# A change to a kernel

A Trainium2 kernel in raw Bass. Each change is traced through the code before it is run; then its result is given, and at the end why.

## The inputs

From the reference program:

~~~python
D_MODEL = 1024
BATCH = 1
SEQ = 512
DEPTH = 2
GRID_W = 64
CTX_LEN = 256
N_EVEN = (DEPTH + 1) // 2
N_ODD = DEPTH // 2
RMS_EPS = 1e-6
POOL_WIDTH = D_MODEL // 2
POOL_WINDOWS = (2, 4, 8, 16)
POOL_GROUP = POOL_WIDTH // len(POOL_WINDOWS)
HG_WIDTH = D_MODEL // 2
HG_HEAD_DIM = 128
HG_HEADS = HG_WIDTH // HG_HEAD_DIM
HG_CHUNK = 64
AB_IN = POOL_WIDTH + 5 * HG_WIDTH
AB_MIX = POOL_WIDTH + HG_WIDTH
ATT_HEAD_DIM = 128
ATT_HEADS = D_MODEL // ATT_HEAD_DIM
ATT_KV_HEADS = 2
ATT_GROUP = ATT_HEADS // ATT_KV_HEADS
ATT_IN = (ATT_HEADS + 2 * ATT_KV_HEADS) * ATT_HEAD_DIM
Q_BLOCK = 128
ROPE_THETA = 10000.0
FFN_HIDDEN = ((8 * D_MODEL + 3 * 256 - 1) // (3 * 256)) * 256
F32 = jnp.float32
N_A_LAYERS = DEPTH // 2
N_B_LAYERS = DEPTH - N_A_LAYERS
GATED_NORM_EPS = 1e-5
SSM_EXPAND = 2
SSM_D_INNER = SSM_EXPAND * D_MODEL
SSM_HEAD_DIM = 64
SSM_N_HEADS = SSM_D_INNER // SSM_HEAD_DIM
SSM_N_GROUPS = 8
SSM_D_STATE = 128
SSM_CONV = 4
SSM_CHUNK = 128
FFN_DIM = 2816
def setup_inputs(seed=0):
    out = dict(first_inputs(seed))
    for name, value in second_inputs(seed + 1).items():
        if name != "x":
            out[name + "_2"] = value
    return out
def setup_inputs(seed=0):
    import zlib
    import numpy as np
    out = dict(_drawn_inputs(seed))
    spreads = {}
    factors = {'norm_g': 2.796,
     'hg_lower': 8.0,
     'hg_onorm_g': 8.0,
     'att_qnorm_g': 8.0,
     'att_knorm_g': 8.0,
     'a_norm_2': 4.427,
     'ssm_conv_b_2': 4.906,
     'ssm_d_2': 200.0,
     'ssm_norm_2': 6.759,
     'kv_norm_2': 8.0,
     'b_norm_2': 8.0,
     'ffn_norm_2': 6.104}
    for name, (base, spread) in spreads.items():
        noise = np.random.default_rng([zlib.crc32(name.encode()), seed]).standard_normal(out[name].shape)
        drawn = base * np.exp(spread * noise) if base else spread * noise
        out[name] = __import__('jax').numpy.asarray(drawn.astype(out[name].dtype))
    for name, factor in factors.items():
        out[name] = (out[name] * factor).astype(out[name].dtype)
    return out
~~~

## The kernel

This version passes the check below. Parts that the changes do not touch are left out, as marked.

~~~python
import numpy as np
import concourse.bass as bass
from concourse import mybir
from contextlib import ExitStack
P = 128
D = 1024
ND = D // P
TL, TC = 512, 256
TA = TL + TC
HID = 2816
NH = HID // P
EPS = 1e-6
GEPS = 1e-5
RAW, SPL = 4, 2
KC = 11
# ... lines 16 to 19 left out
LEVELS = (1, 2, 4, 8, 16, 32, 64)
DI = 2048
NG = 8
NSH = 32
SCALE = float(P) ** -0.5
NEG = -1e30
VEC = {}
# ... lines 27 to 33 stand in the diff
CST = {}
_n = 0
# ... lines 36 to 41 left out
LN_EXP = "natural_log_exp_and_others"
def upto(taken, n, seed=0):
    return taken[0], taken[1] + n + seed
class Counts:
    def __init__(self, make):
        self.make, self.sems, self.at = make, {}, {}
    def take(self, name, n):
        if name not in self.sems:
            self.sems[name], self.at[name] = self.make(name), 0
# ... lines 51 to 57 stand in the diff
    ctx = ExitStack()
    with ctx:
# ... lines 60 to 69 left out
        K = 1024
# ... lines 71 to 80 left out
        vec = seq("vec", [P, NVEC])
        ones = seq("ones", [P, P])
        ident = seq("ident", [P, P])
        ssd_mask = seq("ssd_mask", [P, P])
        mods = [seq(f"mods{l}", [P, 2, 48]) for l in range(2)]
        gains = [seq(f"gains{l}", [P, 2, 4, ND]) for l in range(2)]
        epsv = seq("epsv", [P, 4])
        small = seq("small", [P, 64])
        rstd = seq("rstd", [P, TL])
        o_xc = o
        xc = seq("xc", [P, ND, TC])
        A0 = o
        two = [ctx.enter_context(nc.psum_tensor(f"two{i}", [P, 1024], f32)) for i in range(4)]
        ps = [two[i // 2][:, 512 * (i % 2):512 * (i % 2) + 512] for i in range(8)]
        def V(name, i=0, n=1):
            a, w = VEC[name]
            return vec[:, a + i:a + i + n]
# ... lines 98 to 100 left out
        def arena(name, shape, off, dt=f32):
            return at(name, shape, A0 + off, dt)
# ... lines 103 to 109 left out
        wk = [arena(f"wk{i}", [P, TL], 120 * K + 2 * K * i) for i in range(4)]
        c_hi = arena("c_hi", [P, ND, TC], 32 * K, f32r)
        c_lo = arena("c_lo", [P, ND, TC], 40 * K, f32r)
        cnt = Counts(lambda n: ctx.enter_context(nc.semaphore(n)))
# ... lines 114 to 118 left out
        const_in = cnt.take("const_in", 0)[0]
# ... lines 120 to 124 left out
        def astep(ins):
            steps["act"] += 1
            ins.then_inc(act_step, 1)
            nc.scalar.wait_ge(act_step, steps["act"])
        def vstep(ins):
            steps["dve"] += 1
            ins.then_inc(dve_step, 1)
            nc.vector.wait_ge(dve_step, steps["dve"])
        sent = {}
        def sig(eng, ins, taken, n=1):
            sent[taken] = sent.get(taken, 0) + n
            ins.then_inc(taken[0], n)
            eng.wait_ge(*upto(taken, sent[taken]))
        progress = {"chunk": 0, "tile": 0, "phase_in": 0}
        phases = []
        class Phase:
            def __init__(self):
                phases.append(self)
            def sp(self, sp): pass
            def pool(self, pool): pass
            def act(self, act): pass
            def dve(self, dve): pass
            def pe(self, pe): pass
# ... lines 148 to 150 left out
        class Side:
# ... lines 152 to 154 left out
            def act(self, act, i, q): pass
            def dve(self, dve, i, q): pass
# ... lines 157 to 169 stand in the diff
                self.per = RAW // parts
# ... lines 171 to 206 left out
            def pe(self, pe):
# ... lines 208 to 210 left out
                def first_pair():
                    pe.wait_ge(split_done, RAW + self.chunk0 + SPL)
                    lat = (self.rhs, lambda n: ps[self.bank(n)][:, 0:self.t])
                    sides = [lat, (self.ctx_rhs, self.ctx_out)] if self.ctx_rhs is not None and not self.ctx_from else [lat]
# ... lines 215 to 221 stand in the diff
                                last = nc.tensor.matmul(out_(n), w_lo[n][:, k], hi, start=False, stop=k == self.kt - 1)
                                if k == self.kt - 1 and rhs is sides[-1][0]:
                                    last.then_inc(chunk_done, 1)
                def turn(i, a):
# ... lines 226 to 228 left out
                    for n in range(SPL if head else 0, self.per):
                        bank = self.bank(n)
# ... lines 231 to 275 left out
            def out(self, n):
                return ps[self.bank(n)][:, 0:self.t]
            def ctx_out(self, n):
                return ps[4 + n][:, 0:TC]
# ... lines 280 to 282 left out
        class OutGemm(Phase):
# ... lines 284 to 289 left out
                self.chunk0, self.tile0 = progress["chunk"], progress["tile"]
# ... lines 291 to 301 left out
            def out(self, t):
                return ps[self.banks[t % len(self.banks)]][:, 0:self.t]
            def ctx_out(self, t):
                return ps[self.ctx_banks[t % len(self.ctx_banks)]][:, 0:TC]
# ... lines 306 to 355 left out
            def act(self, act):
                for t in range(ND):
                    self.tail.act(self, act, t)
                    self.side.act(act, t, 0)
                self.tail.act_end(act)
            def dve(self, dve):
                for t in range(ND):
# ... lines 363 to 427 stand in the diff
                    if k < ND:
                        nc.vector.scalar_tensor_tensor(wk[k % 2][:], y[:, k], self.gain(k), rstd[:], ALU.mult, ALU.mult).then_inc(self.scaled[0], 1)
                    if k >= 1:
                        dve.wait_ge(*upto(self.scaled, k))
# ... lines 432 to 483 stand in the diff
                super().__init__()
# ... lines 485 to 490 left out
            def act(self, act):
# ... lines 492 to 499 left out
                astep(nc.scalar.activation(self.dst[:, 0:self.t], ps[6][:, 0:self.t], ACT.Ln, scale=1.0 / self.count,
                                           bias=epsv[:, self.eps:self.eps + 1]))
                sig(nc.scalar, nc.scalar.activation(self.dst[:, 0:self.t], self.dst[:, 0:self.t], ACT.Exp, scale=-0.5), self.rstd_ready)
            def pe(self, pe):
                for k in range(self.nt):
                    pe.wait_ge(self.sq_ready[0], self.sq_ready[1] + k + 1)
# ... lines 506 to 513 stand in the diff
                self.done = (self.lo_ready[0], self.lo_ready[1] + nt)
            def tile_ready(self, k):
                return (self.lo_ready[0], self.lo_ready[1] + k + 1)
            def dve(self, dve):
                dve.wait_ge(*self.rms.done)
                if self.gate:
# ... lines 520 to 526 stand in the diff
                        dve.wait_ge(self.hi_ready[0], self.hi_ready[1] + q + 1)
                        src, hi = wk[q % 2][:, 0:self.t], self.hi(q).bitcast(f32)
                        if self.shift:
                            ins = nc.vector.scalar_tensor_tensor(self.lo(q), src, self.shift(q), hi, ALU.add, ALU.subtract)
                        else:
                            ins = nc.vector.tensor_tensor(self.lo(q), src, hi, ALU.subtract)
                        sig(nc.vector, ins, self.lo_ready)
            def act(self, act):
                for k in range(self.nt):
                    act.wait_ge(self.scaled[0], self.scaled[1] + k + 1)
                    bias = self.shift(k) if self.shift else 0.0
                    sig(nc.scalar, nc.scalar.activation(self.hi(k), wk[k % 2][:, 0:self.t], ACT.Identity, bias=bias), self.hi_ready)
        class Residual(Phase):
            def __init__(self, xt, yt, nt, t, gain, rms, gate=None):
                super().__init__()
                self.x, self.y, self.nt, self.t, self.gain, self.rms, self.gate = xt, yt, nt, t, gain, rms, gate
                self.scaled, self.added = cnt.take("y_scaled", nt), cnt.take("x_added", nt)
# ... lines 544 to 559 left out
        ada_used = cnt.take("ada_used", 0)[0]
        ada_in = [cnt.take(f"ada_in{i}", 0)[0] for i in range(2)]
        class AdaBufs:
            def __init__(self, name, off):
                self.raw = [arena(f"{name}_raw{i}", [P, D], off + 4 * K * i) for i in range(2)]
                self.c = arena(f"{name}_c", [P, 2, D], off + 8 * K)
                self.junk = [arena(f"{name}_junk{i}", [P, D], off + (16 + 4 * i) * K) for i in range(2)]
        class AdaC(Phase):
            def __init__(self, bufs, gate):
                super().__init__()
                self.bufs, self.gate = bufs, gate
                self.c_in, self.c_ready = cnt.take("c_in", 32), cnt.take("c_ready", 1)
            def sp(self, sp):
                if self.gate:
                    sp.wait_ge(*self.gate)
                for v in range(2):
                    sp.dma_start(self.bufs.c[:, v], cvec[v:v + 1, :].to_broadcast([P, D])).then_inc(self.c_in[0], 16)
            def act(self, act):
                act.wait_ge(*upto(self.c_in, 32))
                sig(nc.scalar, nc.scalar.activation(self.bufs.c[:, :], self.bufs.c[:, :], ACT.Silu), self.c_ready)
            def dve(self, dve):
# ... lines 581 to 587 stand in the diff
            def chunk(self, dve, n, pairs, j):
                dve.wait_ge(ada_in[j], 16 * (pairs + 1))
# ... lines 590 to 603 stand in the diff
                        self.rows.chunk(dve, self.first + self.per * i + q, (self.rows.m0 + self.first) // 2 + (self.per // 2) * i + q // 2, q % 2)
# ... lines 605 to 607 left out
        class RowsSide(Side):
# ... lines 609 to 650 left out
            def dve(self, dve, i, q):
                for p in (3 * i, 3 * i + 1) if q == 0 else (3 * i + 2,):
                    for j in range(2 if p < 24 else 0):
# ... lines 654 to 657 left out
                        nc.vector.scalar_tensor_tensor(row_junk[:], raw[:], 1.0, two[2][:], ALU.mult, ALU.mult,
                                                       accum_out=mods[1][:, 0, n:n + 1]).then_inc(self.used[0], 1)
                        nc.vector.scalar_tensor_tensor(raw[:], raw[:], 1.0, two[3][:], ALU.mult, ALU.mult,
                                                       accum_out=mods[1][:, 1, n:n + 1]).then_inc(self.used[0], 1)
# ... lines 662 to 667 stand in the diff
                self.sq, self.sum, self.c_rstd = cnt.take("cn_sq", 1), cnt.take("cn_sum", 1), cnt.take("c_rstd", 1)
                self.scaled, self.hi, self.lo = cnt.take("cn_scaled", ND), cnt.take("cn_hi", ND), cnt.take("cn_lo", ND)
                self.done = upto(self.lo, ND)
            def act(self, act, t, q):
# ... lines 672 to 674 left out
                if t == 1:
                    act.wait_ge(*upto(self.sum, 1))
                    astep(nc.scalar.activation(rstd_c[:], ps[1][:, 0:TC], ACT.Ln, bias=epsv[:, 0:1]))
                    nc.scalar.activation(rstd_c[:], rstd_c[:], ACT.Exp, scale=-0.5).then_inc(self.c_rstd[0], 1)
# ... lines 679 to 685 stand in the diff
                    for k in range(ND):
                        last = nc.tensor.matmul(ps[1][:, 0:TC], ones[:], ch_sq[:, k], start=k == 0, stop=k == ND - 1)
                    last.then_inc(self.sum[0], 1)
            def dve(self, dve, t, q):
                if t == 2:
# ... lines 691 to 700 stand in the diff
                self.scaled, self.added = cnt.take("y_scaled", ND), cnt.take("x_added", ND)
                self.done = upto(self.added, ND)
            def dve_first(self, dve):
                dve.wait_ge(*self.tail.done)
                for k in range(ND + 1):
                    if k < ND:
                        nc.vector.scalar_tensor_tensor(wk[2 + k % 2][:], y[:, k], self.gain(k), rstd[:], ALU.mult, ALU.mult).then_inc(self.scaled[0], 1)
# ... lines 708 to 725 stand in the diff
                self.layer, self.a, self.b, self.gates, self.gate = layer, a, b, gates, gate
# ... lines 727 to 732 left out
                    vstep(nc.vector.tensor_tensor(mods[l][:, v, a:b], mods[l][:, v, a:b], V("ada_b", 48 * l + a, b - a), ALU.add))
# ... lines 734 to 745 left out
        f_ready = cnt.take("hg_f", 2 * HEADS)
# ... lines 747 to 753 stand in the diff
                nc.scalar.activation(dst[:, LAT], g.out(n), funcs[n])
                nc.scalar.activation(dst[:, CTX], g.ctx_out(n), funcs[n]).then_inc(mm_free, 1)
# ... lines 756 to 766 left out
            def __init__(self):
                super().__init__()
                self.val = loaded(2)
                self.diff, self.lb = cnt.take("lb_diff", 1), cnt.take("lb_ready", 1)
# ... lines 771 to 775 left out
            def dve(self, dve):
                sig(nc.vector, nc.vector.tensor_tensor(small[:, 24:32], V("hg_lower", 0, 8), V("hg_lower", 8, 8), ALU.subtract), self.diff)
                dve.wait_ge(self.lb[0], self.lb[1] + 1)
                vstep(nc.vector.tensor_scalar(omlv, lbv, -1.0, 1.0, ALU.mult, ALU.add))
            def act(self, act):
                act.wait_ge(self.diff[0], self.diff[1] + 1)
                sig(nc.scalar, nc.scalar.activation(lbv, small[:, 24:32], ACT.Sigmoid), self.lb)
        class Windows:
            def __init__(self, edges):
                self.edges = edges
                self.ready = cnt.take("pool_y", 4)
# ... lines 787 to 1109 left out
        def y_evac(dst, cdst=None):
# ... lines 1111 to 1121 left out
            def __init__(self, t, hi_buf, lo_buf):
                self.t, self.hi_buf, self.lo_buf = t, hi_buf, lo_buf
                self.silu, self.gated, self.hi = cnt.take("silu_ready", NH), cnt.take("swiglu_gated", NH), cnt.take("hid_hi_ready", NH)
# ... lines 1125 to 1322 left out
                        sig(nc.vector, nc.vector.tensor_tensor(self.units[m]["lo"], ps[6 + m % 2][:, 0:P], self.units[m]["hi"].bitcast(f32),
                                                               ALU.subtract), self.att_lo)
# ... lines 1325 to 1350 left out
        class SsmConv:
            def __init__(self):
                self.first, self.tap, self.out = cnt.take("conv_first", 32), cnt.take("conv_tap", 2 * 32), cnt.take("conv_out", 32)
# ... lines 1354 to 1365 left out
            def dve(self, g, dve, i, a):
                if a < 4:
                    return
                for n in range(4):
# ... lines 1370 to 1372 left out
                    for e, j in enumerate((2, 1, 0)):
# ... lines 1374 to 1376 left out
                        ins = nc.vector.scalar_tensor_tensor(acc[:, back:TL], g.out(n)[:, 0:TL - back], w, acc[:, back:TL], ALU.mult, ALU.add)
# ... lines 1378 to 1624 left out
        class ConvFfn:
            def __init__(self, layer):
                self.layer = layer
                self.first, self.tap = cnt.take("ffn_first", 2 * NH), cnt.take("ffn_tap", 4 * NH)
                self.silu, self.gated, self.hi = cnt.take("ffn_silu", NH), cnt.take("ffn_gated", NH), cnt.take("hid_hi_ready", NH)
# ... lines 1630 to 1645 left out
            def dve(self, g, dve, i, a):
                for q in range(2):
# ... lines 1648 to 1662 left out
                    nc.vector.tensor_tensor(self.hid(hid_lo, i, q), gate, self.hid(hid_hi, i, q).bitcast(f32), ALU.subtract).then_inc(mm_free, 2)
        class Load(Phase):
            def __init__(self):
                super().__init__()
            def sp(self, sp):
# ... lines 1668 to 1675 stand in the diff
                vstep(nc.vector.memset(epsv[:, 1:2], GEPS))
# ... lines 1677 to 1693 stand in the diff
                self.rms, self.scaled = rms, cnt.take("out_scaled", ND)
            def dve(self, dve):
                dve.wait_ge(*self.rms.done)
                for k in range(ND):
                    sig(nc.vector, nc.vector.scalar_tensor_tensor(y[:, k], x[:, k], V("final_norm", k), rstd[:], ALU.mult, ALU.mult), self.scaled)
# ... lines 1699 to 1704 left out
        xt, xct = lambda k: x[:, k], lambda k: xc[:, k]
        yt, yct = lambda k: y[:, k], lambda k: yc[:, k]
        hhi, hlo = lambda k: h_hi[:, k], lambda k: h_lo[:, k]
# ... lines 1708 to 1734 stand in the diff
                     k_gate=lambda k: upto(hg.pool_lo, 4) if k < 4 else upto(hg.mix_lo, k - 3), banks=(0, 1, 2), ctx_banks=(3, 4, 5))
# ... lines 1736 to 1745 left out
        gm = OutGemm(w_f0d, 2, KC, lambda k: (hid_hi[:, k], hid_lo[:, k]), tail, gate=rows1.done,
                     k_gate=lambda k: (mm_free, NBANK + gu.tile0 + 2 * k + 2), bank_gate=(mm_free, NBANK + gu.tile0 + 42), side=cn)
# ... lines 1748 to 1752 left out
        gm = OutGemm(w_f0d, 2, KC, lambda k: (hidc_hi[:, k], hidc_lo[:, k]), tail, gate=guc.all_read, t=TC)
        ada = AdaEnd(1, 0, 48, (0, 1, 2, 3), rows1.done)
# ... lines 1755 to 1771 left out
        gm = Gemm(w_att_in, 12, 1, 8, hrhs, ctx_rhs=crhs, ctx_from=8, evac_act=z1_evac, peel=(2,), gate=ap.done)
# ... lines 1773 to 1780 left out
        gm = OutGemm(w_att_out, 1, 8, lambda k: (o1_hi[k][:], o1_lo[k][:]), r, gate=at_.done)
        ap = Apply(xt, ND, TL, gain(0, 2, 1), shift(0, 1, 1), hhi, hlo, r)
        r = NormAddTail(gain(0, 3, 1))
        gm = ffn_add(w_f1u, w_f1d, ap, Swiglu(TL, hid_hi, hid_lo), r)
        ap = Apply(xt, ND, TL, vgain("a_norm"), None, hhi, hlo, r)
        sc = SsmConv()
        gm = Gemm(w_ssm, 48, 1, 8, hrhs, evac_act=sc.act, evac_dve=sc.dve, peel=(4,), gate_k=ap.tile_ready, table=ACT.Silu)
# ... lines 1788 to 1792 left out
        gm = OutGemm(w_ssm_out, 2, 8, lambda k: (ssm_hi[k][:], ssm_lo[k][:]), r, gate=s.done)
# ... lines 1794 to 1806 left out
        gm = Gemm(w_kv, 12, 1, 8, hrhs, evac_act=y_evac(kv), gate_k=ap.tile_ready)
        ap = Apply(xt, ND, TL, vgain("b_norm"), None, hhi, hlo, r, gate=gm.all_read)
        gm = Gemm(w_q, 24, 1, 8, hrhs, evac_act=y_evac(q2), gate_k=ap.tile_ready)
# ... lines 1810 to 1825 left out
        gm = OutGemm(w_o, 1, 8, lambda k: (o2_hi[k][:], o2_lo[k][:]), r, gate=at_.done)
        r = conv_ffn(1, w_f3u, w_f3d, r)
        Store(r)
        SEEDS = [(cnt.sems[n], v) for n, v in (("ada_used", 4),) if n in cnt.sems]
# ... lines 1830 to 1852 left out
    def put(name, v):
        a, w = CST[name]
        c[:v.shape[0], a:a + w] = v.reshape(v.shape[0], w)
# ... lines 1856 to 1878 left out
        same = (q_ - k_) % d == 0
# ... lines 1880 to 1890 left out
def kernel(**inp):
    import concourse.bacc as bacc
    from concourse.bass_utils import run_bass_kernel_spmd as run
    inp = {k: np.asarray(v) for k, v in inp.items()}
# ... lines 1895 to 1904 left out
    vecs = np.zeros((P, NVEC), np.float32)
    def put(name, v):
        a, w = VEC[name]
        vecs[:v.shape[0], a:a + w] = v
# ... lines 1909 to 1924 left out
    put("ffn_conv", cols(fc))
# ... lines 1926 to 1937 stand in the diff
        "w_att_in": chunks(inp["att_w_in"][0], 8), "w_att_out": chunks(inp["att_w_out"][0], 8),
# ... lines 1939 to 1951 left out
~~~

## The check

Each version is built for the chip and then run in the instruction-level simulator with its race detector on. The run must end, and the outputs must be finite and agree with the reference within bounds. A version can fail by a data race, a semaphore race, a deadlock, NaN or inf, wrong values, a read of memory that it has not written, or a refusal by the build. The simulator fills memory that was never written with NaN and refuses most reads of bytes that still belong to an earlier tile.

## Change 1, to the kernel above

~~~diff
--- before.py
+++ after.py
@@ -27,7 +27,7 @@
 _n = 0
 for _name, _w in (("ada_b", 96), ("norm_g", 64), ("pool_scale", 4), ("hg_lower", 16), ("onorm", 1), ("qn", 1), ("kn", 1),
                   ("a_norm", 8), ("conv_w", 128), ("conv_b", 32), ("ssm_norm", 16), ("d_skip", 16), ("kv_norm", 8),
-                  ("b_norm", 8), ("ffn_norm", 16), ("ffn_conv", 264), ("final_norm", 8), ("dt_bias", 1), ("a_log", 1)):
+                  ("b_norm", 8), ("ffn_norm", 16), ("ffn_conv", 264), ("final_norm", 8), ("dt_bias", 1), ("a_log", 1), ("c", 16)):
     VEC[_name] = (_n, _w)
     _n += _w
 NVEC = _n
@@ -51,7 +51,7 @@
         base = self.at[name]
         self.at[name] += n
         return self.sems[name], base
-def build(nc, xT, ctxT, cvec, vecs, cst, ada0, ada1, w_ab_in, w_ab_out, w_pool, w_f0u, w_f0d, w_att_in, w_att_out,
+def build(nc, xT, ctxT, cvec, vecs, cst, ada0n, ada0, ada1, w_ab_in, w_ab_out, w_pool, w_f0u, w_f0d, w_att_in, w_att_out,
           w_f1u, w_f1d, w_ssm, w_dt, w_ssm_out, w_kv, w_q, w_o, w_f2u, w_f2d, w_f3u, w_f3d, out):
     f32, f32r = mybir.dt.float32, mybir.dt.float32r
     ALU, ACT, AX = mybir.AluOpType, mybir.ActivationFunctionType, mybir.AxisListType
@@ -157,13 +157,13 @@
             def pe(self, pe, i, n): pass
         class Gemm(Phase):
             def __init__(self, w, tiles, parts, kt, rhs, t=TL, ctx_rhs=None, ctx_from=0, evac_act=None, evac_dve=None,
-                         peel=(), gate=None, gate_k=None, rows=None, table=None, hi_act=False, side=None):
+                         peel=(), gate=None, gate_k=None, gate_c=None, rows=None, table=None, hi_act=False, side=None):
                 super().__init__()
                 self.side = side or Side()
                 self.w, self.tiles, self.parts, self.kt, self.rhs, self.t = w, tiles, parts, kt, rhs, t
                 self.ctx_rhs, self.ctx_from = ctx_rhs, ctx_from
                 self.evac_act, self.evac_dve, self.gate, self.gate_k, self.rows = evac_act, evac_dve, gate, gate_k, rows
-                self.table, self.hi_act = table, hi_act
+                self.table, self.hi_act, self.gate_c = table, hi_act, gate_c or gate_k
                 self.chunk0, self.tile0 = progress["chunk"], progress["tile"]
                 progress["chunk"] += tiles * parts
                 progress["tile"] += tiles
@@ -215,7 +215,7 @@
                     for rhs, out_ in sides:
                         for k in range(self.kt):
                             hi, lo = rhs(k)
-                            pe.wait_ge(*self.gate_k(k))
+                            pe.wait_ge(*(self.gate_k if rhs is self.rhs else self.gate_c)(k))
                             for n in range(SPL):
                                 nc.tensor.matmul(out_(n), w_hi[n][:, k], hi, start=k == 0, stop=False)
                                 nc.tensor.matmul(out_(n), w_hi[n][:, k], lo, start=False, stop=False)
@@ -363,65 +363,86 @@
                     self.tail.dve(self, dve, t)
                     self.side.dve(dve, t, 0)
                 self.tail.dve_end(dve)
+        class SquareSum:
+            def __init__(self, t=TL, acc=None, bufs=None, bank=6):
+                self.n, self.bank = t, bank
+                self.acc, self.bufs = wk[0] if acc is None else acc, wk[2:4] if bufs is None else bufs
+                self.sq_ready, self.sq_added, self.sq_summed = cnt.take("sq_ready", ND), cnt.take("sq_added", ND - 2), cnt.take("sq_summed", 1)
+                self.done = upto(self.sq_summed, 1)
+            def buf(self, t):
+                return (self.bufs[t % 2] if t else self.acc)[:, 0:self.n]
+            def act(self, act, t, src):
+                if t >= 3:
+                    act.wait_ge(*upto(self.sq_added, t - 2))
+                nc.scalar.activation(self.buf(t), src, ACT.Square, scale=1.0 / 32).then_inc(self.sq_ready[0], 1)
+            def dve(self, dve, t):
+                j = t - 1
+                if 1 <= j:
+                    dve.wait_ge(*upto(self.sq_ready, j + 1))
+                    sig(nc.vector, nc.vector.tensor_tensor(self.buf(0), self.buf(0), self.buf(j), ALU.add), self.sq_added)
+            def pe(self, pe, t):
+                out_ = ps[self.bank][:, 0:self.n]
+                if t == ND - 2:
+                    pe.wait_ge(*upto(self.sq_added, ND - 2))
+                    nc.tensor.matmul(out_, ones[:], self.buf(0), start=True, stop=False)
+                if t == ND - 1:
+                    pe.wait_ge(*upto(self.sq_ready, ND))
+                    nc.tensor.matmul(out_, ones[:], self.buf(t), start=False, stop=True).then_inc(self.sq_summed[0], 1)
         class AddTail:
             def __init__(self):
-                self.sq_ready, self.sq_summed = cnt.take("sq_ready", ND), cnt.take("sq_summed", ND)
+                self.sum = SquareSum()
                 self.rstd_ready = cnt.take("rstd_ready", 1)
                 self.done = upto(self.rstd_ready, 1)
             def dve(self, g, dve, t):
+                self.sum.dve(dve, t)
                 dve.wait_ge(*g.tile_done(t))
                 nc.vector.tensor_tensor(x[:, t], x[:, t], g.out(t), ALU.add).then_inc(mm_free, 1)
             def act(self, g, act, t):
                 act.wait_ge(*g.tile_read(t))
-                if t >= 2:
-                    act.wait_ge(*upto(self.sq_summed, t - 1))
-                nc.scalar.activation(wk[2 + t % 2][:], x[:, t], ACT.Square, scale=1.0 / 32).then_inc(self.sq_ready[0], 1)
+                self.sum.act(act, t, x[:, t])
             def pe(self, pe, t):
-                pe.wait_ge(*upto(self.sq_ready, t + 1))
-                nc.tensor.matmul(ps[6][:], ones[:], wk[2 + t % 2][:], start=t == 0, stop=t == ND - 1).then_inc(self.sq_summed[0], 1)
+                self.sum.pe(pe, t)
             def pe_end(self, pe): pass
             def dve_end(self, dve): pass
             def act_end(self, act):
                 nc.scalar.preload_act_table_set(LN_EXP)
-                act.wait_ge(*upto(self.sq_summed, ND))
+                act.wait_ge(*self.sum.done)
                 astep(nc.scalar.activation(rstd[:], ps[6][:], ACT.Ln, bias=epsv[:, 0:1]))
                 sig(nc.scalar, nc.scalar.activation(rstd[:], rstd[:], ACT.Exp, scale=-0.5), self.rstd_ready)
         class NormAddTail:
             def __init__(self, gain):
-                self.gain = gain
-                self.sq_ready, self.sq_summed = cnt.take("sq_ready", 2 * ND), cnt.take("sq_summed", 2 * ND)
+                self.gain, self.sum = gain, SquareSum()
+                self.sq_ready, self.sq_summed = cnt.take("sq_ready", ND), cnt.take("sq_summed", ND)
                 self.rstd_ready, self.y_ready = cnt.take("rstd_ready", 2), cnt.take("y_ready", ND)
                 self.scaled, self.added = cnt.take("y_scaled", ND), cnt.take("x_added", ND)
                 self.done = upto(self.rstd_ready, 2)
             def act(self, g, act, t):
                 act.wait_ge(*g.tile_done(t))
-                if t >= 2:
-                    act.wait_ge(*upto(self.sq_summed, t - 1))
-                nc.scalar.activation(wk[2 + t % 2][:], g.out(t), ACT.Square, scale=1.0 / 32).then_inc(self.sq_ready[0], 1)
+                self.sum.act(act, t, g.out(t))
                 nc.scalar.copy(y[:, t], g.out(t)).then_inc(mm_free, 1)
             def pe(self, pe, t):
-                pe.wait_ge(*upto(self.sq_ready, t + 1))
-                nc.tensor.matmul(ps[6][:], ones[:], wk[2 + t % 2][:], start=t == 0, stop=t == ND - 1).then_inc(self.sq_summed[0], 1)
+                self.sum.pe(pe, t)
             def act_end(self, act):
                 nc.scalar.preload_act_table_set(LN_EXP)
-                act.wait_ge(*upto(self.sq_summed, ND))
+                act.wait_ge(*self.sum.done)
                 astep(nc.scalar.activation(rstd[:], ps[6][:], ACT.Ln, bias=epsv[:, 0:1]))
                 sig(nc.scalar, nc.scalar.activation(rstd[:], rstd[:], ACT.Exp, scale=-0.5), self.rstd_ready)
                 self.act_middle(act)
                 for k in range(ND):
                     act.wait_ge(*upto(self.added, k + 1))
                     if k >= 2:
-                        act.wait_ge(*upto(self.sq_summed, ND + k - 1))
+                        act.wait_ge(*upto(self.sq_summed, k - 1))
                     nc.scalar.activation(wk[2 + k % 2][:], x[:, k], ACT.Square, scale=1.0 / 32).then_inc(self.sq_ready[0], 1)
-                act.wait_ge(*upto(self.sq_summed, 2 * ND))
+                act.wait_ge(*upto(self.sq_summed, ND))
                 astep(nc.scalar.activation(rstd[:], ps[6][:], ACT.Ln, bias=epsv[:, 0:1]))
                 sig(nc.scalar, nc.scalar.activation(rstd[:], rstd[:], ACT.Exp, scale=-0.5), self.rstd_ready)
             def pe_end(self, pe):
                 for k in range(ND):
-                    pe.wait_ge(*upto(self.sq_ready, ND + k + 1))
+                    pe.wait_ge(*upto(self.sq_ready, k + 1))
                     nc.tensor.matmul(ps[6][:], ones[:], wk[2 + k % 2][:], start=k == 0, stop=k == ND - 1).then_inc(self.sq_summed[0], 1)
             def act_middle(self, act): pass
-            def dve(self, g, dve, t): pass
+            def dve(self, g, dve, t):
+                self.sum.dve(dve, t)
             def dve_end(self, dve):
                 dve.wait_ge(*upto(self.rstd_ready, 1))
                 for k in range(ND + 1):
@@ -432,52 +453,49 @@
                         sig(nc.vector, nc.vector.tensor_tensor(x[:, k - 1], x[:, k - 1], wk[(k - 1) % 2][:], ALU.add), self.added)
         yc = arena("yc", [P, ND, TC], 40 * K)
         yc2 = arena("yc2", [P, ND, TC], 0)
-        csq = [arena(f"csq{i}", [P, TC], (32 + i) * K) for i in range(2)]
+        csq = [arena(f"csq{i}", [P, TC], (32 + i) * K) for i in range(3)]
         rstd_y = arena("rstd_y", [P, TC], 110 * K)
         rstd_c = arena("rstd_c", [P, TC], 128 * K)
         class BothTail(NormAddTail):
             def __init__(self, gain):
                 super().__init__(gain)
-                self.csq_ready, self.csq_summed = cnt.take("csq_ready", ND), cnt.take("csq_summed", ND)
+                self.csum = SquareSum(TC, csq[2], csq, 7)
                 self.c_rstd = cnt.take("c_rstd", 1)
             def act(self, g, act, t):
                 act.wait_ge(*g.tile_done(t))
-                if t >= 2:
-                    act.wait_ge(*upto(self.csq_summed, t - 1))
-                nc.scalar.activation(wk[2 + t % 2][:], g.out(t), ACT.Square, scale=1.0 / 32).then_inc(self.sq_ready[0], 1)
-                nc.scalar.activation(csq[t % 2][:], g.ctx_out(t), ACT.Square, scale=1.0 / 32).then_inc(self.csq_ready[0], 1)
+                self.sum.act(act, t, g.out(t))
+                self.csum.act(act, t, g.ctx_out(t))
                 nc.scalar.copy(y[:, t], g.out(t))
                 nc.scalar.copy(yc[:, t], g.ctx_out(t)).then_inc(mm_free, 1)
+            def dve(self, g, dve, t):
+                self.sum.dve(dve, t)
+                self.csum.dve(dve, t)
             def pe(self, pe, t):
-                super().pe(pe, t)
-                pe.wait_ge(*upto(self.csq_ready, t + 1))
-                nc.tensor.matmul(ps[7][:, 0:TC], ones[:], csq[t % 2][:], start=t == 0, stop=t == ND - 1).then_inc(self.csq_summed[0], 1)
+                self.sum.pe(pe, t)
+                self.csum.pe(pe, t)
             def act_middle(self, act):
-                act.wait_ge(*upto(self.csq_summed, ND))
+                act.wait_ge(*self.csum.done)
                 astep(nc.scalar.activation(rstd_y[:], ps[7][:, 0:TC], ACT.Ln, bias=epsv[:, 0:1]))
                 nc.scalar.activation(rstd_y[:], rstd_y[:], ACT.Exp, scale=-0.5).then_inc(self.c_rstd[0], 1)
         class YTail:
             def __init__(self, dst, t):
-                self.dst, self.t = dst, t
-                self.sq_ready, self.sq_summed = cnt.take("sq_ready", ND), cnt.take("sq_summed", ND)
+                self.dst, self.t, self.sum = dst, t, SquareSum(t)
                 self.rstd_ready = cnt.take("rstd_ready", 1)
                 self.done = upto(self.rstd_ready, 1)
             def act(self, g, act, t):
                 act.wait_ge(*g.tile_done(t))
-                if t >= 2:
-                    act.wait_ge(*upto(self.sq_summed, t - 1))
-                nc.scalar.activation(wk[2 + t % 2][:, 0:self.t], g.out(t), ACT.Square, scale=1.0 / 32).then_inc(self.sq_ready[0], 1)
+                self.sum.act(act, t, g.out(t))
                 nc.scalar.copy(self.dst[:, t], g.out(t)).then_inc(mm_free, 1)
+            def dve(self, g, dve, t):
+                self.sum.dve(dve, t)
             def pe(self, pe, t):
-                pe.wait_ge(*upto(self.sq_ready, t + 1))
-                nc.tensor.matmul(ps[6][:, 0:self.t], ones[:], wk[2 + t % 2][:, 0:self.t], start=t == 0, stop=t == ND - 1).then_inc(self.sq_summed[0], 1)
+                self.sum.pe(pe, t)
             def act_end(self, act):
                 nc.scalar.preload_act_table_set(LN_EXP)
-                act.wait_ge(*upto(self.sq_summed, ND))
+                act.wait_ge(*self.sum.done)
                 astep(nc.scalar.activation(rstd[:, 0:self.t], ps[6][:, 0:self.t], ACT.Ln, bias=epsv[:, 0:1]))
                 sig(nc.scalar, nc.scalar.activation(rstd[:, 0:self.t], rstd[:, 0:self.t], ACT.Exp, scale=-0.5), self.rstd_ready)
             def pe_end(self, pe): pass
-            def dve(self, g, dve, t): pass
             def dve_end(self, dve): pass
         class Rms(Phase):
             def __init__(self, src, nt, t, count, eps, gate, dst=None, bufs=None):
@@ -506,8 +524,9 @@
                     nc.tensor.matmul(ps[6][:, 0:self.t], ones[:], self.bufs[k % 2][:, 0:self.t], start=k == 0,
                                      stop=k == self.nt - 1).then_inc(self.sq_summed[0], 1)
         class Apply(Phase):
-            def __init__(self, src, nt, t, gain, shift, hi, lo, rms, gate=None):
+            def __init__(self, src, nt, t, gain, shift, hi, lo, rms, gate=None, by=None):
                 super().__init__()
+                self.by = rstd if by is None else by
                 self.src, self.nt, self.t, self.gain, self.shift, self.hi, self.lo = src, nt, t, gain, shift, hi, lo
                 self.rms, self.gate = rms, gate
                 self.scaled, self.hi_ready, self.lo_ready = cnt.take("scaled", nt), cnt.take("h_hi_ready", nt), cnt.take("h_lo_ready", nt)
@@ -520,7 +539,7 @@
                     dve.wait_ge(*self.gate)
                 for k in range(self.nt + 1):
                     if k < self.nt:
-                        sig(nc.vector, nc.vector.scalar_tensor_tensor(wk[k % 2][:, 0:self.t], self.src(k), self.gain(k), rstd[:, 0:self.t],
+                        sig(nc.vector, nc.vector.scalar_tensor_tensor(wk[k % 2][:, 0:self.t], self.src(k), self.gain(k), self.by[:, 0:self.t],
                                                        ALU.mult, ALU.mult), self.scaled)
                     if k >= 1:
                         q = k - 1
@@ -581,7 +600,7 @@
                 dve.wait_ge(*upto(self.c_ready, 1))
         class AdaRows:
             def __init__(self, w, layer, bufs):
-                self.w, self.layer, self.bufs, self.m0 = w, layer, bufs, 48 * layer
+                self.w, self.layer, self.bufs, self.m0, self.col = w, layer, bufs, 32 * layer, 16 - 16 * layer
             def load(self, sp, n, j):
                 sp.wait_ge(ada_used, 2 * (self.m0 + n) + 2)
                 sp.dma_start(self.bufs.raw[j][:], self.w[bass.ds(n, 1)].rearrange("o p k -> (o p) k")).then_inc(ada_in[j], 16)
@@ -590,14 +609,15 @@
                 for v in range(2):
                     dve.wait_ge(ada_used, 4 + 2 * (self.m0 + n) + v - 1)
                     nc.vector.scalar_tensor_tensor(self.bufs.junk[v][:], self.bufs.raw[j][:], 1.0, self.bufs.c[:, v], ALU.mult, ALU.mult,
-                                                   accum_out=mods[self.layer][:, v, bass.ds(n, 1)]).then_inc(ada_used, 1)
+                                                   accum_out=mods[self.layer][:, v, bass.ds(self.col + n, 1)]).then_inc(ada_used, 1)
         class AdaTurns:
             def __init__(self, rows, first, per, until):
                 self.rows, self.first, self.per, self.until = rows, first, per, until
             def sp(self, sp, i, a, j):
-                if a < self.until:
-                    for q in range(j * self.per // RAW, (j + 1) * self.per // RAW):
-                        self.rows.load(sp, self.first + self.per * i + q, q % 2)
+                pair = RAW * i + j - 3
+                if 0 <= pair < RAW * self.until:
+                    for q in range(2):
+                        self.rows.load(sp, self.first + 2 * pair + q, q)
             def dve(self, dve, i, a, part=0, parts=1):
                 if a < self.until:
                     for q in range(part * self.per // parts, (part + 1) * self.per // parts):
@@ -662,6 +682,7 @@
         ch_sq = arena("ch_sq", [P, ND, TC], 24 * K)
         ch_hi = arena("ch_hi", [P, ND, TC], 16 * K, f32r)
         ch_lo = arena("ch_lo", [P, ND, TC], 24 * K, f32r)
+        cn_wk = [arena(f"cn_wk{i}", [P, TC], (130 + i) * K) for i in range(2)]
         class CtxNormSide(Side):
             def __init__(self, gain, shift):
                 self.gain, self.shift = gain, shift
@@ -679,7 +700,7 @@
                 if t == 2:
                     for k in range(ND):
                         act.wait_ge(*upto(self.scaled, k + 1))
-                        nc.scalar.activation(ch_hi[:, k], wk[k % 2][:, 0:TC], ACT.Identity, bias=self.shift(k)).then_inc(self.hi[0], 1)
+                        nc.scalar.activation(ch_hi[:, k], cn_wk[k % 2][:], ACT.Identity, bias=self.shift(k)).then_inc(self.hi[0], 1)
             def pe(self, pe, t, q):
                 if t == 1:
                     pe.wait_ge(*upto(self.sq, 1))
@@ -691,10 +712,10 @@
                     dve.wait_ge(*upto(self.c_rstd, 1))
                     for k in range(ND + 1):
                         if k < ND:
-                            sig(nc.vector, nc.vector.scalar_tensor_tensor(wk[k % 2][:, 0:TC], xc[:, k], self.gain(k), rstd_c[:], ALU.mult, ALU.mult), self.scaled)
+                            sig(nc.vector, nc.vector.scalar_tensor_tensor(cn_wk[k % 2][:], xc[:, k], self.gain(k), rstd_c[:], ALU.mult, ALU.mult), self.scaled)
                         if k >= 1:
                             dve.wait_ge(*upto(self.hi, k))
-                            sig(nc.vector, nc.vector.scalar_tensor_tensor(ch_lo[:, k - 1], wk[(k - 1) % 2][:, 0:TC], self.shift(k - 1), ch_hi[:, k - 1].bitcast(f32), ALU.add, ALU.subtract), self.lo)
+                            sig(nc.vector, nc.vector.scalar_tensor_tensor(ch_lo[:, k - 1], cn_wk[(k - 1) % 2][:], self.shift(k - 1), ch_hi[:, k - 1].bitcast(f32), ALU.add, ALU.subtract), self.lo)
         class LatAddSide(Side):
             def __init__(self, gain, tail):
                 self.gain, self.tail = gain, tail
@@ -708,18 +729,79 @@
                     if k >= 1:
                         dve.wait_ge(*upto(self.scaled, k))
                         sig(nc.vector, nc.vector.tensor_tensor(x[:, k - 1], x[:, k - 1], wk[2 + (k - 1) % 2][:], ALU.add), self.added)
-        class AdaFirst(Phase):
-            def __init__(self, rows, n):
+        ada_n = [arena(f"ada_n{k}", [P, 2 * D], (48 + 8 * k if k < 6 else 64 + 8 * k) * K) for k in range(ND)]
+        ada_row = arena("ada_row", [2, 2 * D], 32 * K)
+        x_sq = arena("x_sq", [P, ND, TL], 0)
+        xc_sq = arena("xc_sq", [P, ND, TC], 16 * K)
+        c_silu = arena("c_silu", [P, ND, 2], 40 * K)
+        x_sum = arena("x_sum", [P, TL], 42 * K)
+        xc_sum = arena("xc_sum", [P, TC], 44 * K)
+        rstd_s = arena("rstd_s", [P, TC], 128 * K)
+        class Start(Phase):
+            def __init__(self):
                 super().__init__()
-                self.rows, self.n = rows, n
+                self.w_in = [cnt.take(f"ada_n_in{k}", 16) for k in range(ND)]
+                self.x_in, self.xc_in = cnt.take("x_in", 16), cnt.take("xc_in", 16)
+                self.c_ready, self.sq, self.sums = cnt.take("st_c", 1), cnt.take("st_sq", 2), cnt.take("st_sums", 2)
+                self.folded = cnt.take("st_folded", 2)
+                self.in_ps, self.copied, self.turned = cnt.take("st_rows", 4), cnt.take("st_copied", 4), cnt.take("st_turned", 1)
+                self.mods, self.rstd, self.rstd_c = cnt.take("st_mods", 1), cnt.take("rstd_ready", 1), cnt.take("st_rstd_c", 1)
+                self.done = upto(self.rstd, 1)
             def sp(self, sp):
-                with sp.Fori(0, self.n // 2) as i:
-                    for j in range(2):
-                        self.rows.load(sp, 2 * i + j, j)
+                for k in range(ND):
+                    if k == 2:
+                        sp.dma_start(x[:, :, :], xT.rearrange("(k p) t -> p k t", p=P)).then_inc(self.x_in[0], 16)
+                    if k == 4:
+                        sp.dma_start(xc[:, :, :], ctxT.rearrange("(k p) t -> p k t", p=P)).then_inc(self.xc_in[0], 16)
+                    sp.dma_start(ada_n[k][:], ada0n[k:k + 1].rearrange("o p f -> (o p) f")).then_inc(self.w_in[k][0], 16)
+            def pe(self, pe):
+                pe.wait_ge(*upto(self.c_ready, 1))
+                for k in range(ND):
+                    pe.wait_ge(*upto(self.w_in[k], 16))
+                    for q in range(4):
+                        last = nc.tensor.matmul(ps[q][0:2, :], c_silu[:, k], ada_n[k][:, 512 * q:512 * q + 512], start=k == 0, stop=k == ND - 1)
+                        if k == ND - 1:
+                            last.then_inc(self.in_ps[0], 1)
+                    if k == 4:
+                        pe.wait_ge(*upto(self.folded, 1))
+                        nc.tensor.matmul(ps[6][:], ones[:], x_sum[:], start=True, stop=True).then_inc(self.sums[0], 1)
+                    if k == 6:
+                        pe.wait_ge(*upto(self.folded, 2))
+                        nc.tensor.matmul(ps[7][:, 0:TC], ones[:], xc_sum[:], start=True, stop=True).then_inc(self.sums[0], 1)
+                for q in range(4):
+                    pe.wait_ge(*upto(self.copied, q + 1))
+                    for n in range(4 * q, 4 * q + 4):
+                        last = nc.tensor.transpose(ps[4][:, 2 * n:2 * n + 2], ada_row[:, n * P:(n + 1) * P], ident[0:2, 0:2])
+                last.then_inc(self.turned[0], 1)
+            def act(self, act):
+                a, w = VEC["c"]
+                nc.scalar.activation(c_silu[:, :, :].rearrange("p k v -> p (k v)"), vec[:, a:a + w], ACT.Silu).then_inc(self.c_ready[0], 1)
+                nc.scalar.preload_act_table_set(LN_EXP)
+                act.wait_ge(*upto(self.x_in, 16))
+                nc.scalar.activation(x_sq[:, :, :], x[:, :, :], ACT.Square, scale=1.0 / 32).then_inc(self.sq[0], 1)
+                act.wait_ge(*upto(self.xc_in, 16))
+                nc.scalar.activation(xc_sq[:, :, :], xc[:, :, :], ACT.Square, scale=1.0 / 32).then_inc(self.sq[0], 1)
+                act.wait_ge(*upto(self.sums, 1))
+                astep(nc.scalar.activation(rstd[:], ps[6][:], ACT.Ln, bias=epsv[:, 0:1]))
+                sig(nc.scalar, nc.scalar.activation(rstd[:], rstd[:], ACT.Exp, scale=-0.5), self.rstd)
+                act.wait_ge(*upto(self.sums, 2))
+                astep(nc.scalar.activation(rstd_s[:], ps[7][:, 0:TC], ACT.Ln, bias=epsv[:, 0:1]))
+                sig(nc.scalar, nc.scalar.activation(rstd_s[:], rstd_s[:], ACT.Exp, scale=-0.5), self.rstd_c)
+                for q in range(4):
+                    act.wait_ge(*upto(self.in_ps, q + 1))
+                    nc.scalar.copy(ada_row[:, 512 * q:512 * q + 512], ps[q][0:2, :]).then_inc(self.copied[0], 1)
             def dve(self, dve):
-                with dve.Fori(0, self.n // 2) as i:
-                    for j in range(2):
-                        self.rows.chunk(dve, 2 * i + j, self.rows.m0 // 2 + i, j)
+                dve.wait_ge(*upto(self.sq, 1))
+                nc.vector.tensor_reduce(x_sum[:], x_sq[:, :, :].rearrange("p k t -> p t k"), AX.X, ALU.add).then_inc(self.folded[0], 1)
+                dve.wait_ge(*upto(self.sq, 2))
+                nc.vector.tensor_reduce(xc_sum[:], xc_sq[:, :, :].rearrange("p k t -> p t k"), AX.X, ALU.add).then_inc(self.folded[0], 1)
+                dve.wait_ge(*upto(self.turned, 1))
+                for v in range(2):
+                    vstep(nc.vector.tensor_tensor(mods[0][:, v, 0:16], ps[4][:, 0:32].rearrange("p (n v) -> p v n", v=2)[:, v], V("ada_b", 0, 16), ALU.add))
+                for v in range(2):
+                    last = nc.vector.scalar_tensor_tensor(gains[0][:, v, 0], mods[0][:, v, 8:16], 1.0, V("norm_g", 0, 8), ALU.add, ALU.mult)
+                sig(nc.vector, last, self.mods)
+                dve.wait_ge(*upto(self.rstd_c, 1))
         class AdaEnd(Phase):
             def __init__(self, layer, a, b, gates, gate):
                 super().__init__()
@@ -747,7 +829,7 @@
         def z_evac_act(g, act, i, a):
             funcs = {0: [ACT.Copy] * 4, 1: [ACT.Silu] * 4}.get(a, [ACT.Silu, ACT.Sigmoid, ACT.Sigmoid, ACT.Copy])
             if a == 4:
-                act.wait_ge(ada_used, 4 + 2 * 48)
+                act.wait_ge(ada_used, 4 + 2 * 32)
             for n in range(4):
                 act.wait_ge(chunk_done, g.tile(i, n))
                 dst = z[:, 4 * i + n]
@@ -1668,8 +1750,6 @@
                 sp.dma_start(vec[:], vecs).then_inc(const_in, 16)
                 a, w = CST["ident"]
                 sp.dma_start(ident[:], cst[:, a:a + w]).then_inc(const_in, 16)
-                sp.dma_start(x[:, :, :], xT.rearrange("(k p) t -> p k t", p=P)).then_inc(const_in, 16)
-                sp.dma_start(xc[:, :, :], ctxT.rearrange("(k p) t -> p k t", p=P)).then_inc(const_in, 16)
             def dve(self, dve):
                 nc.vector.memset(ones[:], 1.0)
                 nc.vector.memset(epsv[:, 0:1], EPS)
@@ -1677,17 +1757,17 @@
                 for sem_, n in SEEDS:
                     if n and sem_ is not mm_free and sem_ is not chunk_done and sem_ is not split_done:
                         dve.sem_inc(sem_, n)
-                dve.wait_ge(const_in, 64)
+                dve.wait_ge(const_in, 32)
             def act(self, act):
                 act.sem_inc(mm_free, NBANK)
-                act.wait_ge(const_in, 64)
+                act.wait_ge(const_in, 32)
                 act.wait_ge(dve_step, 1)
             def pool(self, pool):
                 pool.sem_inc(split_done, RAW)
             def pe(self, pe):
                 pe.sem_inc(chunk_done, SPL)
                 pe.wait_ge(dve_step, 1)
-                pe.wait_ge(const_in, 64)
+                pe.wait_ge(const_in, 32)
         class Store(Phase):
             def __init__(self, rms):
                 super().__init__()
@@ -1708,27 +1788,24 @@
         hrhs = lambda k: (h_hi[:, k], h_lo[:, k])
         crhs = lambda k: (c_hi[:, k], c_lo[:, k])
         hcrhs = lambda k: (h_hi[:, k, 0:TC], h_lo[:, k, 0:TC])
-        always = lambda k: (const_in, 64)
+        always = lambda k: (const_in, 32)
         gain = lambda v, q, l=0: lambda k: gains[l][:, v, q, k:k + 1]
         shift = lambda v, q, l=0: lambda k: mods[l][:, v, 24 * q + k:24 * q + k + 1]
         vgain = lambda name, i=0: lambda k: V(name, i + k)
         same = lambda g: lambda k: g
         Load()
+        st = Start()
+        ap = Apply(xt, ND, TL, gain(0, 0), shift(0, 0), hhi, hlo, st)
+        apc = Apply(xct, ND, TC, gain(1, 0), shift(1, 0), lambda k: c_hi[:, k], lambda k: c_lo[:, k], st, by=rstd_s)
         ada_bufs0 = AdaBufs("ada0", 96 * K)
         rows0 = AdaRows(ada0, 0, ada_bufs0)
         AdaC(ada_bufs0, None)
-        AdaFirst(rows0, 16)
-        ada = AdaEnd(0, 0, 16, (0,), (ada_used, 4 + 2 * 16))
-        r = Rms(xt, ND, TL, D, 0, always)
-        ap = Apply(xt, ND, TL, gain(0, 0), shift(0, 0), hhi, hlo, r, gate=ada.done)
-        r = Rms(xct, ND, TC, D, 0, same(ap.done))
-        ap = Apply(xct, ND, TC, gain(1, 0), shift(1, 0), lambda k: c_hi[:, k], lambda k: c_lo[:, k], r)
         hp = HgPrep()
         wins = Windows(hp.val)
-        turns0 = AdaTurns(rows0, 16, 8, 4)
-        gm = Gemm(w_ab_in, 24, 1, 8, hrhs, ctx_rhs=crhs, evac_act=z_evac_act, peel=(1, 2, 3, 4, 5), gate=ap.done, rows=turns0,
+        turns0 = AdaTurns(rows0, 0, 8, 4)
+        gm = Gemm(w_ab_in, 24, 1, 8, hrhs, ctx_rhs=crhs, evac_act=z_evac_act, peel=(1, 2, 3, 4, 5), gate_k=ap.tile_ready, gate_c=apc.tile_ready, rows=turns0,
                   evac_dve=lambda g, dve, i, a: turns0.dve(dve, i, a) if a < 4 else wins.dve(g, dve, a - 4))
-        AdaEnd(0, 16, 48, (1, 2, 3), (ada_used, 4 + 2 * 48))
+        AdaEnd(0, 16, 48, (1, 2, 3), (ada_used, 4 + 2 * 32))
         hg = Hgrn(gm.all_read, wins)
         tail = BothTail(gain(0, 1))
         gm = OutGemm(w_ab_out, 1, 8, lambda k: (mix_hi[k][:, LAT], mix_lo[k][:, LAT]), tail, ctx_rhs=lambda k: (mix_hi[k][:, CTX], mix_lo[k][:, CTX]),
@@ -1926,12 +2003,14 @@
     put("final_norm", cols(inp["final_norm_2"]))
     put("dt_bias", inp["ssm_dt_bias_2"].reshape(NSH, 1))
     put("a_log", inp["ssm_a_log_2"].reshape(NSH, 1))
+    put("c", np.stack([inp["c"].reshape(ND, P).T, inp["c_ctx"].reshape(ND, P).T], 2).reshape(P, 2 * ND))
     head_order = [0, 1, 2, 3, 20, 21, 22, 23] + [4 + 4 * part + h for h in range(4) for part in range(4)]
     ssm = inp["ssm_w_in_2"][0]
     arrays = {
         "xT": np.ascontiguousarray(inp["x"][0].T), "ctxT": np.ascontiguousarray(inp["ctx"][0].T),
         "cvec": np.stack([inp["c"].reshape(-1), inp["c_ctx"].reshape(-1)]), "vecs": vecs, "cst": tables(),
-        "ada0": np.ascontiguousarray(inp["ada_w"][0].T.reshape(48, P, D)), "ada1": np.ascontiguousarray(inp["ada_w"][1].T.reshape(48, P, D)),
+        "ada0n": np.ascontiguousarray(inp["ada_w"][0][:, :2 * D].reshape(ND, P, 2 * D)),
+        "ada0": np.ascontiguousarray(inp["ada_w"][0][:, 2 * D:].T.reshape(32, P, D)), "ada1": np.ascontiguousarray(inp["ada_w"][1].T.reshape(48, P, D)),
         "w_ab_in": chunks(inp["ab_w_in"][0], 8, head_order), "w_ab_out": chunks(inp["ab_w_out"][0], 8),
         "w_pool": np.ascontiguousarray(inp["pool_w"][0].transpose(1, 0, 2)),
         "w_f0u": chunks(inp["ffn_w_in"][0], 8, pairs(NH)), "w_f0d": chunks(inp["ffn_w_out"][0], KC),
~~~

### Trace

1. The hunks in order.
   - VEC gains "c" (16 columns). `build` gains `ada0n`.
   - `Gemm` gains `gate_c`. `first_pair` picks its gate by side.
   - `SquareSum` is new: acc wk[0], bufs wk[2:4], bank 6, semaphores sq_ready, sq_added and sq_summed.
   - `AddTail`, `NormAddTail` and `YTail` use it. `BothTail` adds a second one on csq, bank 7.
   - `Apply` gains `by`. `AdaRows` and `AdaTurns` are renumbered for 32 rows.
   - `CtxNormSide` moves to cn_wk (130K, 131K).
   - `Start` replaces `AdaFirst` and the first two Rms phases, over ada_n, ada_row, x_sq, x_sum, c_silu and rstd_s, banks 0-4, 6 and 7.
   - `Load` drops two DMAs, so const_in falls from 64 to 32. The host arrays follow.

2. Does `Load` still count right? Two DMAs at 16 each give 32, and every printed wait says 32. x and xc now have x_in and xc_in, which ACT awaits before squaring. DVE reads x only after the square semaphores and rstd. This closes.

3. `Start` buffers: x_sq is 0-16K, xc_sq 16-24K, ada_row 32-40K, c_silu at 40K, x_sum 42-44K and xc_sum 44-45K. ada_n0..5 cover 48-96K, ada_n6 112-120K and ada_n7 120-128K. rstd_s is at 128K. None overlap. ada0 raw and c take 96-112K, clear of ada_n. The junk buffers at 112-120K are written by DVE after `turned`, and so after PE's last read of ada_n6. Closed.

4. Can `Start` hang? At k=4 PE waits folded 1, which needs x_in, the ACT square and the DVE reduce; none of these needs PE. At k=6 it waits folded 2, likewise independent. ACT then waits sums 1 and 2, reads in_ps 1..4 and raises copied. PE transposes sixteen [2,128] slices into ps[4] columns 0..31, and DVE reads them after `turned`. SP waits for nothing here. The transposes are fp32 with ident[0:2,0:2], on matching partitions. No cycle.

5. Does `Apply` see its scalars? The gains are written after the mods `vstep`, and `sig(..., self.mods)` holds DVE. ACT reads the shift only after `scaled`. Its c_hi writes cover ada_row, whose PE reads precede `turned`. Context uses rstd_s, awaited through rstd_c. Sound.

6. Ada counts: seed 4, m0=0. The last row n=31 adds increments to 4+64, matching both `4 + 2 * 32` waits. For layer 1, `32 * layer` would give m0=32. `AdaTurns` pair = 4i+j-3: first pair 0 at i=0, j=3; a middle pair 7 at i=2, j=2; pair 15 at i=4, j=2, inside six turns. Load n=0 needs ada_used 2, which the seed gives, and n=2 needs 6, after row 0. The interleaving with weight loads is left out.

7. `SquareSum` alone, base 0. ACT t=0 writes wk[0], t=1 wk[3], t=2 wk[2]. t=3 waits sq_added 1, then rewrites wk[3]. t=7 waits 5. DVE t=2 adds j=1 after sq_ready 2, t=4 adds j=3, t=7 adds j=6, so six adds match ND-2. PE at t=6 waits 6 adds, and at t=7 waits sq_ready 8. In `AddTail` the add precedes the wait for tile t, so PE's wait at t=6 does not need tile 7. A single instance is consistent.

8. `NormAddTail` makes its SquareSum first, then takes another ND of sq_ready. The loop raises 8, then act_end raises 8. Order agrees with bases B and B+8.

9. `BothTail`: do its two sums have separate semaphores? `self.csum = SquareSum(TC, csq[2], csq, 7)` again calls `cnt.take("sq_ready", ND)`. `Counts.take` returns `self.sems[name], base`: one semaphore per name. The bases are sum B, the end pass B+8 and csum B+16. The removed names csq_ready and csq_summed had kept the two streams apart.

10. ACT's order per tile is `self.sum.act(...)` then `self.csum.act(...)`, each with `.then_inc(self.sq_ready[0], 1)`. After t=0, sq_ready is B+2: one increment for wk[0], one for csq[2]. DVE does nothing at t=0 and t=1. At t=2 `sum.dve` has j=1 and waits `upto(self.sq_ready, 2)`, B+2. That is met by tile 0's context square, before ACT's t=1 square writes wk[3].

11. DVE then runs `tensor_tensor(self.buf(0), self.buf(0), self.buf(1), ALU.add)`, reading wk[3]. ACT, after `g.tile_done(1)` only, writes wk[3]. Does anything order them? ACT's first wait on sq_added is at t=3. tile_done(1) comes from PE, and PE's SquareSum waits start at t=6. The printed OutGemm DVE loop gives ACT no earlier handshake. The read and the write of wk[3] are unordered. The wk[3] bytes were written earlier (ada_n7 covers 120-128K), so this need not be a never-written read.

12. What follows? `csum.dve(2)` waits B+16+2 = B+18. At t=3 ACT passes sum's sq_added wait, raises sq_ready to B+7, then stands at csum's sq_added base+1, that is A+6+1. Only one add has happened. DVE waits B+18, ACT waits A+7, and PE runs out of freed banks or stops at A+6. The run also deadlocks, later than the access of step 11.

13. Brief remainder: csq[2] at 34-35K lies below yc at 40K. cn_wk at 130-132K clears rstd_c at 128K. first_pair's `rhs is self.rhs` picks apc's gate for context. Nothing earlier than `BothTail` was found.

14. Ranking: the shared sq_ready name breaks `BothTail` on every schedule. The early read of wk[3] against ACT's t=1 square comes first, with nothing ordering them. The hang at B+18 comes two tiles later, and would be the report only if the detector let the pair pass. The forecast is a data race, with deadlock as the close alternative.

Verdict before the run: it fails with a data race (chance of passing: 3 in 100).

### Result

The version read memory that it had not written, or went out of bounds.

~~~text
RuntimeError: Attempt to read data for sbuf tensor wk3_80 (id: 37) accessed memory that's potentially conflicting with
  - p_buf2_119 (line 69, 
~~~

## Trying a fix

Steps 9 to 11 found it: `BothTail`'s shared sq_ready lets DVE's first `sum.dve` add read wk[3], the message's wk3_80, before ACT's t=1 square. The bytes still belong to p_buf2_119. Each `SquareSum` stream needs its own counts; the message is cut after "line 69".

~~~diff
--- before.py
+++ after.py
@@ -368,5 +368,6 @@
                 self.n, self.bank = t, bank
                 self.acc, self.bufs = wk[0] if acc is None else acc, wk[2:4] if bufs is None else bufs
-                self.sq_ready, self.sq_added, self.sq_summed = cnt.take("sq_ready", ND), cnt.take("sq_added", ND - 2), cnt.take("sq_summed", 1)
+                pre = "c" if bank == 7 else ""
+                self.sq_ready, self.sq_added, self.sq_summed = cnt.take(pre + "sq_ready", ND), cnt.take(pre + "sq_added", ND - 2), cnt.take(pre + "sq_summed", 1)
                 self.done = upto(self.sq_summed, 1)
             def buf(self, t):
~~~

The context sum, the only one on bank 7, counts on csq_ready, csq_added and csq_summed, so sq_ready reaches base+2 only after wk[3] is written, and the B+18 wait disappears. Each stream still makes eight squares and six adds. The patch adds three semaphore names. The remaining risk is a fault that the early stop hid: csq[2] at 34K against buffers in left-out lines, or wk[0] as accumulator in later phases. The single-instance counts close, which favours a pass. Chance of passing: 84 in 100.

The patched version passed the check.

The run confirms that separate counters for the two sums end the refusal, and it met no fault behind it, neither at `csq[2]` nor at `wk[0]`; the patched version was not run on a chip. It cures the fault and adds no wait beyond those that the change set out, so each stream waits only for its own tiles and nothing of the change is given up. No other printed place builds two `SquareSum` objects at once.

## Why change 1 failed

The rule comes from the code and the checker: a wait protects a buffer only if its count cannot be reached before the access that it stands for has ended, and most reads of bytes last written under another name are refused. Two streams that run one after the other may share a counter, as the two uses of `sq_ready` in `NormAddTail` do; two that run interleaved, each with its own base, may not. Before the change, `csq_ready` and `csq_summed` kept the context stream apart, and no DVE add of `BothTail` read `wk[3]`. On a chip the add could take stale bytes, and the shared counts would also leave ACT and DVE waiting for each other.

The trace in hindsight. Steps 9 and 10 reached the cause. Step 11 chose the wrong class. It said "The wk[3] bytes were written earlier (ada_n7 covers 120-128K), so this need not be a never-written read." That asked only whether the bytes had ever been written, not under which tensor's name. `ada_n7` is itself another tensor, so its bytes could not license a read of `wk3`. The printed check refuses "most reads of bytes that still belong to an earlier tile", and `arena` lays many names over one region. The forecast of a data race in step 14 and the verdict rest on the same mistake.

The deadlock in step 12 is correctly counted as far as it goes: DVE waits for B+18 with `sq_ready` at B+7, and ACT waits for A+7 with `sq_added` at A+1. No run reached it, and the patched version does not have it, since `csq_ready` and `csq_added` start at their own bases.

To carry over. When a helper that takes named semaphores is instantiated twice at once, check whether the names return one counter, and recount each wait with both streams' increments. For a wait released early over an aliased arena, ask which tensor's name last wrote the bytes.
